# A change to a kernel

A Trainium2 kernel in raw Bass. Each change is traced through the code before it is run; then its result is given, and at the end why.

## The inputs

From the reference program:

~~~python
D_MODEL = 1024
BATCH = 1
SEQ = 128
DEPTH = 2
DEC_BATCH = 1
DEC_SEQ = 256
PAST_LEN = 128
GRID_W = 64
NA_HEADS = 8
NA_HEAD_DIM = 64
NA_WIDTH = NA_HEADS * NA_HEAD_DIM
WIN_R = 8
WIN_C = 16
NA_QB = WIN_C
NA_KBW = 2 * WIN_C
CTX_QBLOCK = 128
NEG_INF = -1e30
RET_HEADS = 4
RET_DK = 64
RET_DV = 128
RET_QK_WIDTH = RET_HEADS * RET_DK
RET_V_WIDTH = RET_HEADS * RET_DV
RET_CHUNK = 64
RET_GN_EPS = 1e-5
ROPE_BASE = 10000.0
RWKV_HEADS = 8
RWKV_N = 64
RWKV_WIDTH = RWKV_HEADS * RWKV_N
RWKV_LORA_W = 64
RWKV_LORA_A = 64
RWKV_LORA_G = 128
RWKV_DECAY_SCALE = 0.606531
RWKV_GN_EPS = 64e-5
RWKV_SIZES = (RWKV_WIDTH, RWKV_WIDTH, RWKV_WIDTH, RWKV_LORA_W, RWKV_LORA_W, RWKV_LORA_A, RWKV_LORA_A, RWKV_LORA_G)
RWKV_SHIFT_WIDTH = 3 * RWKV_WIDTH + 2 * RWKV_LORA_W + 2 * RWKV_LORA_A + RWKV_LORA_G
N_BRANCH = 3
BRANCH_WIDTH = 512
P_IN = 3 * NA_WIDTH + 2 * RET_QK_WIDTH + 2 * RET_V_WIDTH + RWKV_SHIFT_WIDTH + N_BRANCH * D_MODEL
PEER_HEADS = 8
PEER_NKEYS = 128
~~~

The reference program's inputs, by name, type and shape:

~~~text
x_prompt: float32 [1, 128, 1024]
x_sample: float32 [1, 256, 1024]
cache_na_k: float32 [1, 2, 8, 128, 64]
cache_na_v: float32 [1, 2, 8, 128, 64]
state_ret: float32 [1, 2, 2, 4, 64, 128]
state_rwkv: float32 [1, 2, 2, 8, 64, 64]
c: float32 [1, 1024]
c_ctx: float32 [1024]
w_mod: float32 [2, 1024, 6144]
b_mod: float32 [2, 6144]
w_in: float32 [2, 1024, 8064]
na_rpb: float32 [2, 8, 15, 31]
ret_decay_logit: float32 [2, 2, 4]
ret_gn_w: float32 [2, 512]
ret_gn_b: float32 [2, 512]
rwkv_mu: float32 [2, 1920]
rwkv_w0: float32 [2, 2, 512]
rwkv_w_up: float32 [2, 2, 64, 512]
rwkv_a0: float32 [2, 2, 512]
rwkv_a_up: float32 [2, 2, 64, 512]
rwkv_g_up: float32 [2, 128, 512]
rwkv_k_k: float32 [2, 512]
rwkv_k_a: float32 [2, 512]
rwkv_r_k: float32 [2, 8, 64]
rwkv_gn_w: float32 [2, 512]
rwkv_gn_b: float32 [2, 512]
w_br: float32 [2, 3, 512, 1024]
w_out: float32 [2, 1024, 1024]
ln_a_g: float32 [2, 1024]
ln_a_b: float32 [2, 1024]
ln_f_g: float32 [2, 1024]
ln_f_b: float32 [2, 1024]
peer_wq: float32 [2, 1024, 1024]
peer_keys: float32 [2, 8, 2, 128, 64]
peer_u: float32 [2, 16384, 1024]
peer_v: float32 [2, 16384, 1024]
~~~

## The kernel

This version passes the check below. Parts that the changes do not touch are left out, as marked.

~~~python
from contextlib import ExitStack
import numpy as np
import concourse.bass as bass
from concourse import mybir
ALU = mybir.AluOpType
ACT = mybir.ActivationFunctionType
F32 = mybir.dt.float32
U32 = mybir.dt.uint32
BF16 = mybir.dt.bfloat16
X_AXIS = mybir.AxisListType.X
P = 128
D = 1024
KT = D // P
DEPTH = 2
NT = 3
T = NT * P
# ... lines 17 to 19 left out
HN = 8
# ... lines 21 to 33 left out
Q_NA, K_NA, V_NA, Q_RT, K_RT, V_RT, G_RT, R_RW, K_RW, V_RW, W_RW, A_RW, GL_RW = (
    0, 4, 8, 12, 14, 16, 20, 24, 28, 32, 36, 37, 38)
NZ = 39
# ... lines 37 to 45 left out
def shape_constants():
    p = np.arange(P)
    parts = {}
    parts["ident"] = np.eye(P)
    parts["iota"] = np.tile(np.arange(P), (P, 1))
    parts["headsum"] = (p[:, None] // 64 == p[None, :] // 64)
# ... lines 52 to 54 left out
    partner = np.where(first, p + 16, p - 16)
    swap = np.zeros((P, P))
    swap[partner, p] = np.where(first, -1.0, 1.0)
    parts["swap"] = swap
    pos = np.arange(256)
    freqs = (1.0 / (10000.0 ** (np.arange(16, dtype=np.float32) / np.float32(16)))).astype(np.float32)
    axis_pos = np.where(half[:, None] == 0, pos[None] // GRID_W, pos[None] % GRID_W).astype(np.float32)
    ang = (axis_pos * freqs[within % 16][:, None]).astype(np.float32)
    parts["cos"] = np.cos(ang)
    parts["sin"] = np.sin(ang)
    cq, ck = p % GRID_W, np.arange(GRID_W)
    start = np.clip(cq - WIN_C // 2, 0, GRID_W - WIN_C)
    rel = ck[None] - start[:, None]
    parts["window"] = np.where((rel >= 0) & (rel < WIN_C), 0.0, -1e30)
    diff = (p[None, :] - p[:, None]).astype(np.float32)
    parts["dist"] = np.abs(diff)
    parts["tri_f"] = diff >= 0
    parts["tri_b"] = diff <= 0
    parts["far_f"] = P + diff
    parts["far_b"] = P - diff
    parts["age_f"] = np.tile(pos + 1.0, (P, 1))
    parts["age_b"] = np.tile(256.0 - pos, (P, 1))
    parts["left"] = np.stack([127.0 - p, 1.0 * p], 1)
    s = (p % C)[:, None]
    t = np.arange(C)[None]
    parts["before"] = np.concatenate([s < t, s > t], 1)
    parts["upto"] = np.concatenate([s <= t, s >= t], 1)
    lv = []
    for j in range(LEVELS):
        b = 1 << j
        same = (s // (2 * b)) == (t // (2 * b))
        lv += [same & (s // b % 2 == 0) & (t // b % 2 == 1), same & (s // b % 2 == 1) & (t // b % 2 == 0)]
# ... lines 87 to 92 stand in the diff
        cols.append(np.asarray(v, np.float32))
        where[k] = slice(n, n + v.shape[1])
        n += v.shape[1]
    return np.ascontiguousarray(np.concatenate(cols, 1)), where
CONSTS, WHERE = shape_constants()
def build(nc, a, out):
    y_prompt, y_sample, new_na_k, new_na_v, new_state_ret, new_state_rwkv = out
    ctx = ExitStack()
    with ctx:
# ... lines 102 to 104 left out
        def sem(name):
            if name not in sems:
                sems[name] = ctx.enter_context(nc.semaphore(name))
            return sems[name]
        const = sb("const", [P, WHERE["reverse"].start])
        X = sb("X", [P, NT, D])
        hT = sb("hT", [P, KT, T])
        gate = sb("gate", [P, 2, NSEQ, D])
        lnp = sb("lnp", [P, 2, D])
        ring = sb("ring", [P, 2, RING])
        arena = sb("arena", [P, 28672])
        modT = sb("modT", [P, 32, NSEQ])
        silT = sb("silT", [P, 16])
        par = sb("par", [P, NPAR])
        stat = sb("stat", [P, 40])
        decl = sb("decl", [P, 48])
        small = sb("small", [P, 72])
        ps = [ctx.enter_context(nc.psum_tensor(f"ps{i}", [P, 512], F32)) for i in range(6)]
        ps67 = ctx.enter_context(nc.psum_tensor("ps67", [P, 1024], F32))
        ps += [ps67[:, 0:512], ps67[:, 512:1024]]
        def K(name):
            return const[:, WHERE[name]]
        def area(at, n, **kw):
            v = arena[:, at:at + n]
            return v.rearrange(kw.pop("r"), **kw) if kw else v
        ident = K("ident")
        TL = T
        ZT = arena[:, 0:NZ * TL].rearrange("p (z t) -> p z t", t=TL)
        oT = arena[:, NZ * TL:(NZ + 12) * TL].rearrange("p (b z t) -> p b z t", b=3, t=TL)
        TMP = (NZ + 12) * TL
        block = ctx.enter_context(nc.Block())
        chain = {"dve": 0, "act": 0}
        def linker(eng, key):
            def link(ins):
                chain[key] += 1
                ins.then_inc(sem(key + "_chain"), 1)
                eng.wait_ge(sem(key + "_chain"), chain[key])
            return link
# ... lines 143 to 149 left out
        def act_root(act, v):
            turns["act"] += 1
            act.wait_ge(sem("square_ready"), turns["act"])
            nc.scalar.activation(v, v, ACT.Sqrt).then_inc(sem("root_ready"), 1)
        NCHUNK = 12 + 10 + 6 + 3 + 2 + 2
        def chunk_source(l, c):
            if c < 12:
                return a["w_mod"][l].rearrange("(k p) n -> p k n", p=P)[:, :, 512 * c:512 * (c + 1)], KT, 512
            c -= 12
            w_in = a["w_in"][l].rearrange("(k p) n -> p k n", p=P)
            if c < 10:
                w = 512 if c < Z_FULL else NZ * P - 512 * Z_FULL
                return w_in[:, :, 512 * c:512 * c + w], KT, w
            c -= 10
            if c < 6:
                return w_in[:, :, GATE_COL + 512 * c:GATE_COL + 512 * (c + 1)], KT, 512
# ... lines 166 to 171 left out
            return w[l].rearrange("(k p) n -> p k n", p=P)[:, :, 512 * c:512 * (c + 1)], KT, 512
# ... lines 173 to 176 left out
        def chunk_here(eng, l, c):
            n = chunk_no(l, c)
            eng.wait_ge(sem(f"chunk_in{n % 2}"), 16 * (n // 2 + 1))
            _, k, w = chunk_source(l, c)
            return slot(n, k, w)
        def chunk_released(eng, n):
            l, c = divmod(n, NCHUNK)
            if c < 12:
                eng.wait_ge(sem("mod_mm"), 12 * l + c + 1)
            elif c < 22:
                eng.wait_ge(sem("proj"), NZ * l + min(4 * (c - 12) + 4, NZ))
            elif c < 28:
                eng.wait_ge(sem("gate_mm"), 24 * l + 4 * (c - 22) + 4)
# ... lines 190 to 196 stand in the diff
        row_no = [arena[:, 16256 + P * t:16256 + P * (t + 1)].bitcast(U32) for t in range(NT)]
        row_dot, row_gelu, row_g, row_w = ([arena[:, at + P * t:at + P * (t + 1)] for t in range(NT)]
                                           for at in (16640, 17024, 17408, 17792))
        diag = [arena[:, 18176 + P * b:18176 + P * (b + 1)] for b in range(4)]
        product = [arena[:, 18688 + D * b:18688 + D * (b + 1)] for b in range(2)]
        NBUF = 4
        urow = [arena[:, 20736 + D * b:20736 + D * (b + 1)] for b in range(NBUF)]
        vrow = [arena[:, D * b:D * (b + 1)] for b in range(NBUF)]
        NROW = NT * P
        GROUP = 16
        LAG = 32
        STAGE = TMP
        crow = area(STAGE, 128)
        prow = area(STAGE + 128, 128)
        bmod = area(STAGE + 256, 6144)
# ... lines 212 to 219 left out
        NB = TMP
# ... lines 221 to 230 left out
        def ln_rows(pool, l, g, b, which):
            n = 2 * l + which
            if which == 0:
                pool.wait_ge(sem("rw_gate"), l + 1)
            else:
                pool.wait_ge(sem("x_done"), n * NT)
            pool.dma_start(lnp[:, 0, :], a[g][l:l + 1, :].to_broadcast([P, D])).then_inc(sem("ln_in"), 16)
            pool.dma_start(lnp[:, 1, :], a[b][l:l + 1, :].to_broadcast([P, D])).then_inc(sem("ln_in"), 16)
        mrow = area(STAGE + 256 + 6144, 1024, r="p (b n) -> p b n", b=2)
        sil_tmp = area(STAGE + 256 + 6144 + 1024, 32)
        def pe_cond(pe):
            pe.wait_ge(sem("const_in"), 16)
            pe.wait_ge(sem("c_in"), 32)
            nc.tensor.transpose(ps[0][:, 0:16], crow[0:16, :], ident[0:16, 0:16]).then_inc(sem("cond_T"), 1)
# ... lines 245 to 247 left out
        def dve_cond(dve):
            dve.wait_ge(sem("cond_sig"), 1)
            nc.vector.tensor_tensor(silT[:, :].rearrange("p (k s) -> p s k", s=2),
# ... lines 251 to 253 left out
        def pe_mod(pe, l):
            if l == 0:
                pe.wait_ge(sem("cond_sil"), 1)
            pe.wait_ge(sem("param_in"), 16 * (len(PARAMS) + 2) * (l + 1))
            if l:
                pe.wait_ge(sem("peer_res"), 6 * l)
            nc.tensor.transpose(ps[4][:, 0:NPAR], prow[0:NPAR, :], ident[0:NPAR, 0:NPAR]).then_inc(sem("par_T"), 1)
            def finish(c):
                pe.wait_ge(sem("mod_row"), 12 * l + c + 1)
                if c >= 2:
                    pe.wait_ge(sem("mod_out"), 12 * l + c - 1)
                part = c // 2
                dst = ps[2 + c % 2]
# ... lines 267 to 286 stand in the diff
            finish(11)
        def dve_mod(dve, l):
# ... lines 289 to 300 stand in the diff
        def dve_mod_out(dve, l, c):
            dve.wait_ge(sem("mod_spread"), 12 * l + c + 1)
            part = c // 2
# ... lines 304 to 308 left out
            else:
                j = (0, 1, None, 2, 3)[part]
                nc.vector.tensor_scalar(modT[:, 8 * j + 4 * (c % 2):8 * j + 4 * (c % 2) + 4, :],
                                        ps[2 + c % 2][:, 0:8].rearrange("p (z s) -> p z s", s=2),
                                        1.0 if j % 2 else 0.0, None, ALU.add).then_inc(sem("mod_out"), 1)
        XN = TMP
        def xnorm(t):
            return area(XN + D * (t % 2), D)
        def dve_layer_norm(dve, link, dst, src):
            for i in range(2):
                nc.vector.bn_stats(stat[:, 6 * i:6 * i + 6], src[:, 512 * i:512 * (i + 1)]).then_inc(sem("dve_chain"), 1)
                chain["dve"] += 1
            dve.wait_ge(sem("dve_chain"), chain["dve"])
            rsqrt(dve, link, nc.vector.bn_aggr(stat[:, 12:14], stat[:, 0:12]), stat[:, 13:14], EPS, ALU.add)
            return nc.vector.tensor_scalar(dst, src, stat[:, 12:13], stat[:, 13:14], ALU.subtract, ALU.mult)
# ... lines 324 to 339 stand in the diff
                for hh in range(2):
                    q = 2 * t + hh
# ... lines 342 to 358 stand in the diff
                    act.wait_ge(sem("norm_T"), 6 * n + q + 1)
# ... lines 360 to 369 stand in the diff
            pe.wait_ge(sem("h_ready"), 6 * (2 * l + 1))
            if l == 0:
                pe.wait_ge(sem("mod_out"), 12)
            for z in range(NZ):
                c, j = divmod(z, 4)
                if j == 0:
                    w = chunk_here(pe, l, 12 + c)
# ... lines 377 to 381 left out
                for k in range(KT):
                    ins = nc.tensor.matmul(ps[6 + z % 2][:, 0:T], w[:, k, P * j:P * (j + 1)], hT[:, k, :],
                                           start=(k == 0), stop=(k == KT - 1))
# ... lines 385 to 415 left out
        def pe_bias(pe, l, half):
# ... lines 417 to 419 left out
            for i in range(4):
                at = NB + 512 * (4 * half + i)
                ins = nc.tensor.matmul(ps[i][:, :], reverse, arena[:, at:at + 512], start=True, stop=True)
            ins.then_inc(sem("bias_turned"), 1)
        def dve_bias(dve, l, half):
            dve.wait_ge(sem("bias_turned"), 2 * l + half + 1)
            for i in range(4):
                at = NB + 512 * (4 * half + i)
                ins = nc.vector.tensor_tensor(arena[:, at:at + 512].rearrange("p (a b) -> p a b", b=GRID_W),
                                              ps[i][:, :].rearrange("p (a b) -> p a b", b=GRID_W),
                                              K("window").rearrange("p (o b) -> p o b", o=1).to_broadcast([P, 8, GRID_W]),
                                              ALU.add)
            ins.then_inc(sem("bias_ready"), 1)
        def z_ready(eng, l, tiles=NZ):
            n = NZ * l + tiles
            eng.wait_ge(sem("z_act"), (n + 1) // 2)
            eng.wait_ge(sem("z_dve"), n // 2)
# ... lines 437 to 439 left out
        def pool_na(pool, l):
            pool.wait_ge(sem("mod_out"), 12 * (l + 1))
            pool.wait_ge(sem("norm_T"), 6 * (2 * l + 1))
# ... lines 443 to 448 left out
            for h in range(HN):
                for tq in range(2):
                    for r in range(2):
                        at = ((l * HN + h) * 15 + 7 - (2 * tq + r)) * 31 + 15 - 63
                        pool.dma_start(bias[64 * r:64 * r + 64, 2 * h + tq, :].rearrange("p (a b) -> p a b", a=4),
                                       bass.AP(rpb.tensor, at, [[1, 64], [31, 4], [1, 64]])).then_inc(sem("bias_in"), 16)
# ... lines 455 to 460 left out
        def pe_na_start(pe, l):
# ... lines 462 to 464 left out
            for z in range(4):
                ins = nc.tensor.transpose(ps[0][:, P * z:P * (z + 1)], ckin[:, P * z:P * (z + 1)], ident)
            ins.then_inc(sem("na_T"), 1)
            for t in range(NT):
                for z in range(4):
                    ins = nc.tensor.transpose(ps[1 + t][:, P * z:P * (z + 1)], ZT[:, V_NA + z, P * t:P * (t + 1)], ident)
# ... lines 471 to 474 left out
        def pe_na_step(pe, l, n):
# ... lines 476 to 500 left out
            if m >= 0:
# ... lines 502 to 505 left out
                dst = ps[3 + (h // 2) % 2][64 * (h % 2):64 * (h % 2) + 64, P * t:P * (t + 1)]
# ... lines 507 to 513 left out
        def act_na_start(act, l):
            for i, dst in enumerate([ckT.rearrange("p z t -> p (z t)"), vtok[:, 0, :], vtok[:, 1, :], vtok[:, 2, :], ktok0]):
                act.wait_ge(sem("na_T"), 5 * l + i + 1)
                nc.scalar.activation(dst, ps[i][:, :], ACT.Copy).then_inc(sem("na_tok"), 1)
# ... lines 518 to 597 left out
        def pe_ret(pe, l):
# ... lines 599 to 626 left out
            for t in range(NT):
                bank = ps[(6, 7, 0)[t]]
                for h in range(RH):
                    rows = slice(64 * (h % 2), 64 * (h % 2) + 64)
                    dst = bank[:, P * h:P * (h + 1)]
# ... lines 632 to 637 left out
                    for j in range(2):
                        at = 512 * h + 256 * j + i
# ... lines 640 to 706 left out
        def dve_ret(dve, link, l):
# ... lines 708 to 719 left out
            kk = ZT[:, K_RT:K_RT + 2, :]
            nc.vector.tensor_scalar(kk, kk, DH ** -0.5, None, ALU.mult).then_inc(sem("ret_rope"), 1)
# ... lines 722 to 770 left out
        ZW = T * 4
# ... lines 772 to 785 left out
        def unit(i):
            at = 4 * ZW + 512 * i if i < 12 else (TMP + 5 * ZW + 512 * (i - 12) if i < 14 else W_RW * T)
# ... lines 788 to 804 left out
        def dve_shift(dve, link, l, z):
# ... lines 806 to 808 left out
            nc.vector.tensor_tensor(shift[:, 1:T - 1], v[:, 0:T - 2], v[:, 2:T], ALU.add).then_inc(sem("rw_sides"), 1)
# ... lines 810 to 817 left out
        def pool_rwkv(pool, l):
            if l:
                pool.wait_ge(sem("x_done"), 2 * l * NT)
# ... lines 821 to 896 left out
        def pe_rwkv_step(pe, l, m, chunks):
# ... lines 898 to 913 left out
            def v_at(d, z, rows):
                at = 256 * (1 - d if swapped else d) + 64 * z
# ... lines 916 to 1031 left out
        def dve_rwkv(dve, link, l):
# ... lines 1033 to 1042 left out
            for d in range(2):
# ... lines 1044 to 1050 left out
                else:
# ... lines 1052 to 1055 left out
                    nc.vector.tensor_tensor(w_LW, w_L, w_LW, ALU.add).then_inc(sem("rw_L"), 1)
                nc.vector.tensor_tensor(w_B[d], w_kk, w_E, ALU.mult)
                for z in range(4):
                    ins = nc.vector.tensor_scalar(w_K[d][:, z, :], w_E[:, z, :], -1.0, pcol("rwkv_k_a", z), ALU.add, ALU.mult)
                link(ins)
                link(nc.vector.scalar_tensor_tensor(flat(w_K[d]), flat(w_K[d]), 1.0, flat(k_), ALU.add, ALU.mult))
# ... lines 1062 to 1079 left out
            def wide(v):
                return v.rearrange("p (g o) -> p g o", o=1).to_broadcast([P, 24, C])
            link(nc.vector.tensor_reduce(w_tot, w_Og, X_AXIS, ALU.add))
# ... lines 1083 to 1085 left out
            link(nc.vector.tensor_reduce(w_tot, w_sq, X_AXIS, ALU.add))
            rsqrt(dve, link, nc.vector.tensor_scalar(w_tot, w_tot, 1.0 / C, None, ALU.mult), w_tot, RWKV_EPS, ALU.add)
# ... lines 1088 to 1094 left out
            link(nc.vector.tensor_tensor(w_E, w_E, w_N, ALU.add))
# ... lines 1096 to 1099 left out
        def dve_rwkv_step(dve, link, l, m, chunks):
# ... lines 1101 to 1106 left out
                nc.vector.tensor_tensor(part(u_G, d), scores(2 + d, 0), both("before", d), ALU.mult)
# ... lines 1108 to 1114 left out
            def masked(j):
                for d in range(2):
                    lv = K("levels")[:, P * j + 64 * d:P * j + 64 * d + 64].rearrange("p (o t) -> p o t", o=1)
                    nc.vector.tensor_tensor(part(u_Ms[j % 2], d), part(u_A, d), lv.to_broadcast([P, 4, 64]), ALU.mult)\
                        .then_inc(sem("rw_M"), 1)
            eye = K("eye64").rearrange("p (o t) -> p o t", o=1).to_broadcast([P, 4, 64])
            masked(0)
            for j in range(LEVELS):
# ... lines 1123 to 1126 left out
                for d in range(2):
                    def bank(at, d=d):
                        return ps[d][:, at:at + 256].rearrange("p (z t) -> p z t", z=4)
# ... lines 1130 to 1144 left out
            for d in range(2):
                o = w_Oc[:, chunks[d], :]
                link(nc.vector.tensor_tensor(o, o, ps[4][:, 256 * d:256 * (d + 1)], ALU.add))
            dve.wait_ge(sem("rw_S"), m + 1)
            link(nc.vector.tensor_tensor(u_X, u_S, ps[5][:, :], ALU.add))
            for d in range(2):
                e = w_ends[:, d, :, chunks[d]].rearrange("p (z o) -> p z o", o=1).to_broadcast([P, 4, 64])
                ins = nc.vector.tensor_tensor(part(u_S, d), part(u_X, d), e, ALU.mult)
            ins.then_inc(sem("rw_state"), 1)
            dve.wait_ge(sem("rw_state"), m + l + 1 + (1 if m % NS >= 2 else 0))
# ... lines 1155 to 1161 stand in the diff
                    w = chunk_here(pe, l, 22 + z // 4)
                if z == 0:
                    pe.wait_ge(sem("rw_affine"), l + 1)
                if z >= 4:
                    pe.wait_ge(sem("gate_act"), 24 * l + z - 3)
                for k in range(KT):
                    ins = nc.tensor.matmul(ps[z % 4][:, 0:T], w[:, k, P * (z % 4):P * (z % 4) + P], hT[:, k, :],
                                           start=(k == 0), stop=(k == KT - 1))
                ins.then_inc(sem("gate_mm"), 1)
            pe.wait_ge(sem("rw_done"), l + 1)
            for b in range(3):
                w = chunk_here(pe, l, 28 + b)
                for z in range(8):
# ... lines 1175 to 1177 left out
                    for k in range(4):
                        ins = nc.tensor.matmul(ps[4 + n % 4][:, 0:T], w[:, k, P * z:P * (z + 1)], oT[:, b, k, :],
                                               start=(k == 0), stop=(k == 3))
# ... lines 1181 to 1202 stand in the diff
                dve.wait_ge(sem("branch_mm"), 24 * l + n + 1)
                dve.wait_ge(sem("gate_act"), 24 * l + n + 1)
                bank = ps[4 + n % 4][:, 0:T]
                if b == 0:
                    nc.vector.tensor_tensor(merged[:, z, :], bank, g_T[:, n, :], ALU.mult).then_inc(sem("branch_dve"), 1)
# ... lines 1208 to 1210 left out
                ins = nc.vector.tensor_tensor(merged[:, z, :], merged[:, z, :], m_tmp[n % 2], ALU.add)
                if b == 2:
                    ins.then_inc(sem("merged"), 1)
# ... lines 1214 to 1223 stand in the diff
            tmp = res_tmp[which][(t + c) % 2]
# ... lines 1225 to 1239 stand in the diff
        sc = arena[:, 5120:11264].rearrange("p (h s t k) -> p h s t k", h=PH, s=2, t=NT)
        top_v = arena[:, 11264:12032].rearrange("p (t s h k) -> p t s h k", t=NT, s=2, h=PH)
        top_i = arena[:, 12032:12800].bitcast(U32).rearrange("p (t s h k) -> p t s h k", t=NT, s=2, h=PH)
# ... lines 1243 to 1247 left out
        cand_all = arena[:, 12800:12800 + UH * NCAND].rearrange("p (h x) -> p h x", h=UH)
        eqs_all = [arena[:, 13344 + 1024 * s:14368 + 1024 * s] for s in range(2)]
        TOP = 15392
        def tops(at, n, dt=F32):
            v = arena[:, TOP + at:TOP + at + n]
# ... lines 1253 to 1264 left out
        def pool_keys(pool, l):
            pool.wait_ge(sem("x_done"), NT * (2 * l + 1))
            pool.dma_start(keys_in.rearrange("p h (s d) -> p h s d", s=2),
                           a["peer_keys"][l].rearrange("h s k d -> k h s d")).then_inc(sem("keys_in"), 16)
        def pe_select(pe, l):
            pe.wait_ge(sem("h_ready"), 6 * (2 * l + 2))
            pe.wait_ge(sem("keys_in"), 16 * (l + 1))
            for h in range(PH):
                ins = nc.tensor.transpose(ps[h // 4][:, P * (h % 4):P * (h % 4) + P], keys_in[:, h, :], ident)
                if h % 4 == 3:
                    ins.then_inc(sem("keys_turned"), 1)
            def query(h):
                w = chunk_here(pe, l, 33 + h // 4)
                if h >= 2:
                    pe.wait_ge(sem("query_act"), 8 * l + h - 1)
                for k in range(KT):
                    ins = nc.tensor.matmul(ps[4 + h % 2][:, 0:T], w[:, k, P * (h % 4):P * (h % 4) + P], hT[:, k, :],
                                           start=(k == 0), stop=(k == KT - 1))
# ... lines 1283 to 1300 left out
        def act_select(act, l):
            act.wait_ge(sem("x_done"), NT * (2 * l + 1))
# ... lines 1303 to 1337 left out
        def pick(link, s, nh):
# ... lines 1339 to 1342 left out
            link(nc.vector.tensor_tensor(
                e4, e4, tif_all[:, s, 0:nh, :].rearrange("p h (o a) -> p h o a", o=1).to_broadcast([P, nh, TOPK, TOPK]),
# ... lines 1345 to 1347 left out
            while n > 1:
                link(nc.vector.tensor_tensor(e3[:, :, 0:n], e3[:, :, 0:n], e3[:, :, n:2 * n], ALU.add))
                yield
                n //= 2
            link(nc.vector.tensor_tensor(ij[:, s, :].rearrange("p (x o) -> p x o", o=1), e3[:, :, 0:1], e3[:, :, 1:2],
                                         ALU.add))
            yield
        def select_unit(dve, link, l, u):
# ... lines 1356 to 1367 left out
            nc.vector.tensor_tensor(
                cand[:, :, 0:FULL * TOPK].rearrange("p h (a b) -> p h a b", a=FULL),
                top_v[:, t, 0, hs, 0:FULL].rearrange("p h (a o) -> p h a o", o=1).to_broadcast([P, nh, FULL, TOPK]),
                top_v[:, t, 1, hs, :].rearrange("p h (o b) -> p h o b", o=1).to_broadcast([P, nh, FULL, TOPK]), ALU.add)
            yield
            link(nc.vector.tensor_tensor(cand[:, :, FULL * TOPK:NCAND], top_v[:, t, 0, hs, FULL:TOPK],
                                         top_v[:, t, 1, hs, 0:1].to_broadcast([P, nh, TOPK - FULL]), ALU.add))
# ... lines 1375 to 1378 left out
            nc.vector.tensor_tensor(f, f, fmax.rearrange("p (h o) -> p h o", o=1).to_broadcast([P, nh, TOPK]),
# ... lines 1380 to 1389 left out
            nc.vector.tensor_tensor(ff_[:, 0, :], ff_[:, 0, :], tail, ALU.add)
            link(nc.vector.tensor_tensor(ff_[:, 1, :], ff_[:, 1, :], tail, ALU.subtract))
            yield
            for s in range(2):
                link(nc.vector.tensor_tensor(
                    eqs_all[s][:, 0:nx * TOPK].rearrange("p (x a) -> p x a", a=TOPK),
                    ff_[:, s, :].rearrange("p (x o) -> p x o", o=1).to_broadcast([P, nx, TOPK]),
                    K("iota")[:, 0:TOPK].rearrange("p (o a) -> p o a", o=1).to_broadcast([P, nx, TOPK]),
# ... lines 1398 to 1401 left out
            link(nc.vector.scalar_tensor_tensor(ij[:, 0, :], ij[:, 0, :], float(NKEYS), ij[:, 1, :], ALU.mult, ALU.add))
            yield
            nc.vector.tensor_scalar(row_no[t][:, TOPK * h0:TOPK * (h0 + nh)], ij[:, 0, :], float(l * NKEYS * NKEYS),
                                    None, ALU.add).then_inc(sem("chosen"), 1)
            yield
        def dve_softmax(dve, link, l, u):
# ... lines 1408 to 1411 left out
            link(nc.vector.tensor_reduce(fsum, f, X_AXIS, ALU.add))
            link(nc.vector.reciprocal(fsum, fsum))
            link(nc.vector.tensor_tensor(row_g[t][:, TOPK * h0:TOPK * (h0 + nh)].rearrange("p (h k) -> p h k", h=nh), f,
                                         fsum.rearrange("p (h o) -> p h o", o=1).to_broadcast([P, nh, TOPK]), ALU.mult))
        u_rows = a["peer_u"].rearrange("l e d -> (l e) d")
        v_rows = a["peer_v"].rearrange("l e d -> (l e) d")
        def pool_rows(pool, l):
            base = NROW * l
            for n in range(NROW + LAG):
                if n < NROW:
                    t, k = divmod(n, P)
                    if n in UNIT_AT:
                        pool.wait_ge(sem("chosen"), NUNIT * l + UNIT_AT.index(n) + 1)
                    if n >= NBUF:
                        pool.wait_ge(sem("u_used"), base + n - NBUF + 1)
                    pool.indirect_dma_start(urow[n % NBUF], None, u_rows,
                                            bass.IndirectOffsetOnAxis(ap=row_no[t][:, k:k + 1], axis=0))\
                        .then_inc(sem(f"u_in{n % NBUF}"), 16)
                m = n - LAG
                if m >= 0:
                    t, k = divmod(m, P)
                    if m == 0:
                        pool.wait_ge(sem("score_act"), 16 * (l + 1))
                    if m >= NBUF:
                        pool.wait_ge(sem("v_used"), base + m - NBUF + 1)
                    pool.indirect_dma_start(vrow[m % NBUF], None, v_rows,
                                            bass.IndirectOffsetOnAxis(ap=row_no[t][:, k:k + 1], axis=0))\
                        .then_inc(sem(f"v_in{m % NBUF}"), 16)
        def row_here(eng, which, l, n):
            per = NROW // NBUF
            eng.wait_ge(sem(f"{which}_in{n % NBUF}"), 16 * (per * l + n // NBUF + 1))
# ... lines 1443 to 1448 stand in the diff
                dve.wait_ge(sem("row_gelu"), groups * l + c + 1)
                nc.vector.tensor_tensor(row_w[t][:, cols], row_gelu[t][:, cols], row_g[t][:, cols], ALU.mult)\
                    .then_inc(sem("row_w"), 1)
            for _ in select_unit(dve, link, l, 0):
                pass
            for n in range(NROW):
                t, k = divmod(n, P)
# ... lines 1456 to 1461 left out
                if n >= 2:
                    dve.wait_ge(sem("u_used"), base + n - 1)
                nc.vector.tensor_tensor_reduce(product[n % 2].rearrange("p (c d) -> p c d", c=2),
                                               urow[n % NBUF].rearrange("p (c d) -> p c d", c=2), h_bank, 1.0, 0.0, ALU.mult, ALU.add,
# ... lines 1466 to 1469 left out
                    dve_softmax(dve, link, l, u)
                if n % GROUP == 4 and n > GROUP:
                    weigh(n // GROUP - 1)
# ... lines 1473 to 1479 stand in the diff
                t, k = divmod(GROUP * c, P)
                cols = slice(k, k + GROUP)
                if GROUP * c in UNIT_AT:
# ... lines 1483 to 1485 left out
                act.wait_ge(sem("u_used"), NROW * l + GROUP * (c + 1))
                nc.scalar.activation(row_gelu[t][:, cols], row_dot[t][:, cols], ACT.Gelu).then_inc(sem("row_gelu"), 1)
            gelu(0)
            for c in range(groups):
# ... lines 1490 to 1492 left out
                for n in range(GROUP * c, GROUP * (c + 1)):
                    t, k = divmod(n, P)
                    if n >= 4:
# ... lines 1496 to 1501 stand in the diff
            for hh in range(2):
# ... lines 1503 to 1517 stand in the diff
            pe.wait_ge(sem("h_ready"), 6 * (2 * l + 2))
            pe_token_rows(pe, l, 0)
            pe_select(pe, l)
            pe_rows(pe, l)
# ... lines 1522 to 1535 stand in the diff
            sp.dma_start(X[:, 0, :], a["x_prompt"][0]).then_inc(sem("x_in"), 16)
            sp.dma_start(X[:, 1:3, :], a["x_sample"][0].rearrange("(t p) d -> p t d", p=P)).then_inc(sem("x_in"), 16)
            for l in range(DEPTH):
# ... lines 1539 to 1545 left out
        def _(pool):
            pool.dma_start(crow[0:8, :], a["c_ctx"].rearrange("(k p) -> k p", p=P)).then_inc(sem("c_in"), 16)
            pool.dma_start(crow[8:16, :], a["c"][0].rearrange("(k p) -> k p", p=P)).then_inc(sem("c_in"), 16)
            for l in range(DEPTH):
                if l:
                    pool.wait_ge(sem("u_used"), NROW * l)
                for nm, n in PARAMS:
                    pool.dma_start(prow[PAR[nm]:PAR[nm] + n, :], par_srcs[nm](l)).then_inc(sem("param_in"), 16)
                for s in range(2):
                    pool.dma_start(bmod[s:s + 1, :], a["b_mod"][l:l + 1, :]).then_inc(sem("param_in"), 16)
# ... lines 1556 to 1566 left out
            pool.wait_ge(sem("x_done"), 2 * DEPTH * NT)
            pool.dma_start(y_prompt[0], X[:, 0, :]).then_inc(sem("stored"), 16)
            pool.dma_start(y_sample[0].rearrange("(t p) d -> p t d", p=P), X[:, 1:3, :]).then_inc(sem("stored"), 16)
# ... lines 1570 to 1583 left out
        def _(act):
            link = linker(act, "act")
# ... lines 1586 to 1595 left out
        def _(dve):
            link = linker(dve, "dve")
            dve_cond(dve)
            for l in range(DEPTH):
                dve_mod(dve, l)
                dve_norm(dve, link, 2 * l)
                dve_proj(dve, link, l)
# ... lines 1603 to 1609 stand in the diff
       "rwkv_g_up", "rwkv_k_k", "rwkv_k_a", "rwkv_r_k", "rwkv_gn_w", "rwkv_gn_b", "w_br", "w_out", "ln_a_g", "ln_a_b",
       "ln_f_g", "ln_f_b", "peer_wq", "peer_keys", "peer_u", "peer_v"]
OUTS = [(1, 128, 1024), (1, 256, 1024), (1, 2, 8, 128, 64), (1, 2, 8, 128, 64), (1, 2, 2, 4, 64, 128), (1, 2, 2, 8, 64, 64)]
def kernel(**inputs):
# ... lines 1614 to 1617 left out
    for name in INS + ["consts"]:
        x = CONSTS if name == "consts" else np.ascontiguousarray(inputs[name])
# ... lines 1620 to 1625 left out
~~~

## The check

Each version is built for the chip and then run in the instruction-level simulator with its race detector on. The run must end, and the outputs must be finite and agree with the reference within bounds. A version can fail by a data race, a semaphore race, a deadlock, NaN or inf, wrong values, a read of memory that it has not written, or a refusal by the build. The simulator fills memory that was never written with NaN and refuses most reads of bytes that still belong to an earlier tile.

## Change 1, to the kernel above

~~~diff
--- before.py
+++ after.py
@@ -87,6 +87,7 @@
     parts["levels"] = np.concatenate(lv, 1)
     parts["carry"] = np.tile((np.arange(T) % C != 0), (P, 1))
     parts["eye64"] = np.tile(np.eye(C), (2, 1))
+    parts["quarter"] = p[:, None] % 32 == np.arange(2)[None]
     parts["reverse"] = (p[:, None] // 64 == p[None, :] // 64) & (p[:, None] % 64 == 63 - p[None, :] % 64)
     where, cols, n = {}, [], 0
     for k, v in parts.items():
@@ -190,7 +191,7 @@
             elif c < 31:
                 eng.wait_ge(sem("branch_mm"), 8 * (3 * l + c - 28) + 8)
             elif c < 33:
-                eng.wait_ge(sem("out_mm"), NT * (2 * l + c - 31) + NT)
+                eng.wait_ge(sem("out_mm"), 6 * l + c - 31 + 5)
             else:
                 eng.wait_ge(sem("query_mm"), 4 * (2 * l + c - 33) + 4)
         h_bank = ps67[:, :].rearrange("p (c d) -> p c d", c=2)
@@ -267,20 +268,21 @@
                 if part in (2, 5):
                     for s in range(NSEQ):
                         d = dst if s == 0 else ps[5 + c % 2]
-                        ins = nc.tensor.matmul(d[:, :], K("ident")[0:2, s:s + 1].to_broadcast([2, P]),
-                                               mrow[0:2, c % 2, :], start=True, stop=True)
+                        ins = nc.tensor.matmul(d[:, :], K("quarter")[:, s:s + 1].to_broadcast([P, P]),
+                                               mrow[:, c % 2, :], start=True, stop=True)
                 else:
                     for j in range(4):
-                        ins = nc.tensor.transpose(dst[:, 2 * j:2 * j + 2], mrow[0:2, c % 2, P * j:P * (j + 1)],
-                                                  ident[0:2, 0:2])
+                        ins = nc.tensor.matmul(dst[:, 2 * j:2 * j + 2], mrow[:, c % 2, P * j:P * (j + 1)], K("quarter"),
+                                               start=True, stop=True)
                 ins.then_inc(sem("mod_spread"), 1)
             for c in range(12):
                 w = chunk_here(pe, l, c)
                 if c >= 2:
                     pe.wait_ge(sem("mod_row"), 12 * l + c - 1)
                 for k in range(KT):
-                    ins = nc.tensor.matmul(ps[c % 2][0:2, :], silT[:, 2 * k:2 * k + 2], w[:, k, :],
-                                           start=(k == 0), stop=(k == KT - 1))
+                    j = 32 * (k % 4)
+                    ins = nc.tensor.matmul(ps[c % 2][j:j + 2, :], silT[:, 2 * k:2 * k + 2], w[:, k, :],
+                                           start=(k < 4), stop=(k >= 4), tile_position=(0, j))
                 ins.then_inc(sem("mod_mm"), 1)
                 if c:
                     finish(c - 1)
@@ -289,12 +291,16 @@
             dve.wait_ge(sem("param_in"), 16 * (len(PARAMS) + 2) * (l + 1))
             dve.wait_ge(sem("par_T"), l + 1)
             nc.vector.tensor_copy(par[:, :], ps[4][:, 0:NPAR]).then_inc(sem("par_ready"), 1)
+            nc.vector.memset(mrow, 0.0).then_inc(sem("row_clear"), 1)
+            dve.wait_ge(sem("row_clear"), l + 1)
             for c in range(12):
                 dve.wait_ge(sem("mod_mm"), 12 * l + c + 1)
                 if c >= 2:
                     dve.wait_ge(sem("mod_spread"), 12 * l + c - 1)
-                nc.vector.tensor_tensor(mrow[0:2, c % 2, :], ps[c % 2][0:2, :], bmod[0:2, 512 * c:512 * (c + 1)],
-                                        ALU.add).then_inc(sem("mod_row"), 1)
+                nc.vector.tensor_tensor(mrow[0:2, c % 2, :], ps[c % 2][0:2, :], bmod[0:2, 512 * c:512 * (c + 1)], ALU.add)
+                for j in (32, 64, 96):
+                    ins = nc.vector.tensor_copy(mrow[j:j + 2, c % 2, :], ps[c % 2][j:j + 2, :])
+                ins.then_inc(sem("mod_row"), 1)
                 if c:
                     dve_mod_out(dve, l, c - 1)
             dve_mod_out(dve, l, 11)
@@ -324,16 +330,20 @@
         def act_norm_roots(act):
             for t in range(NT):
                 act_root(act, stat[:, 13:14])
+        def dve_norm_tile(dve, n, t):
+            if t == 2:
+                dve.wait_ge(sem("norm_T"), 6 * n + 2)
+            dve_layer_norm(dve, linker(dve, "dve"), xnorm(t), X[:, t, :]).then_inc(sem("normed"), 1)
+            dve.wait_ge(sem("normed"), NT * n + t + 1)
         def dve_norm(dve, link, n):
             if n == 0:
                 dve.wait_ge(sem("x_in"), 32)
             if n % 2 == 0:
                 dve.wait_ge(sem("mod_out"), 12 * (n // 2 + 1))
             for t in range(NT):
-                if t == 2:
-                    dve.wait_ge(sem("norm_T"), 6 * n + 2)
-                dve_layer_norm(dve, link, xnorm(t), X[:, t, :]).then_inc(sem("normed"), 1)
-                dve.wait_ge(sem("normed"), NT * n + t + 1)
+                dve_norm_tile(dve, n, t)
+        def norm_bank(n, q):
+            return ps[4 * (n % 2) + q % 4]
         def pe_norm(pe, n):
             for t in range(NT):
                 pe.wait_ge(sem("normed"), NT * n + t + 1)
@@ -342,17 +352,18 @@
                     if q >= 4:
                         pe.wait_ge(sem("h_ready"), 6 * n + q - 3)
                     for k in range(4):
-                        ins = nc.tensor.transpose(ps[q % 4][:, P * k:P * (k + 1)],
+                        ins = nc.tensor.transpose(norm_bank(n, q)[:, P * k:P * (k + 1)],
                                                   xnorm(t)[:, P * (4 * hh + k):P * (4 * hh + k + 1)], ident)
                     ins.then_inc(sem("norm_T"), 1)
         def act_norm(act, n):
-            act_norm_roots(act)
+            if n % 2 == 0:
+                act_norm_roots(act)
             act.wait_ge(sem("mod_out"), 12 * (n // 2 + 1))
             if n % 2:
                 act.wait_ge(sem("gate_mm"), 24 * (n // 2 + 1))
             elif n:
                 act.wait_ge(sem("tok_T"), 6 * (n // 2))
-            for t in range(NT):
+            def evict(t):
                 s = min(t, 1)
                 for hh in range(2):
                     q = 2 * t + hh
@@ -360,10 +371,20 @@
                     for k in range(4):
                         kk = 4 * hh + k
                         j = 16 * (n % 2)
-                        ins = nc.scalar.activation(hT[:, kk, P * t:P * (t + 1)], ps[q % 4][:, P * k:P * (k + 1)],
+                        ins = nc.scalar.activation(hT[:, kk, P * t:P * (t + 1)], norm_bank(n, q)[:, P * k:P * (k + 1)],
                                                    ACT.Identity, bias=modT[:, j + kk, s:s + 1],
                                                    scale=modT[:, j + 8 + kk, s:s + 1])
                     ins.then_inc(sem("h_ready"), 1)
+            for t in range(NT):
+                if n % 2:
+                    act_root(act, stat[:, 13:14])
+                    act_root(act, stat[:, 13:14])
+                    if t:
+                        evict(t - 1)
+                else:
+                    evict(t)
+            if n % 2:
+                evict(NT - 1)
         def out_wait(eng, q, act_sem, dve_sem):
             eng.wait_ge(sem(act_sem if q % 2 == 0 else dve_sem), q // 2 + 1)
         def pe_proj(pe, l):
@@ -1155,7 +1176,7 @@
         g_T = arena[:, 0:24 * T].rearrange("p (z t) -> p z t", t=T)
         merged = arena[:, 24 * T:32 * T].rearrange("p (z t) -> p z t", t=T)
         m_tmp = [arena[:, TMP + T * b:TMP + T * (b + 1)] for b in range(2)]
-        res_tmp = [[arena[:, at + 512 * b:at + 512 * (b + 1)] for b in range(2)] for at in (TMP + 1024, 0)]
+        res_tmp = [[arena[:, at + 512 * b:at + 512 * (b + 1)] for b in range(2)] for at in (TMP + 2048, 27136)]
         def pe_merge(pe, l):
             for z in range(24):
                 if z % 4 == 0:
@@ -1181,22 +1202,22 @@
                     ins.then_inc(sem("branch_mm"), 1)
             pe.wait_ge(sem("merged"), 8 * (l + 1))
             pe.wait_ge(sem("gate_act"), 24 * (l + 1))
-            for c in range(2):
-                w = chunk_here(pe, l, 31 + c)
-                for t in range(NT):
-                    n = NT * c + t
-                    if n >= 4:
-                        pe.wait_ge(sem("res_dve"), 6 * l + n - 3)
-                    for k in range(KT):
-                        ins = nc.tensor.matmul(ps[n % 4][:, :], merged[:, k, P * t:P * (t + 1)], w[:, k, :],
-                                               start=(k == 0), stop=(k == KT - 1))
-                    ins.then_inc(sem("out_mm"), 1)
+            for n in range(6):
+                t, c = divmod(n, 2)
+                if t == 0:
+                    w_half = [None, None] if c == 0 else w_half
+                    w_half[c] = chunk_here(pe, l, 31 + c)
+                if n >= 4:
+                    pe.wait_ge(sem("res_dve"), 6 * l + n - 3)
+                for k in range(KT):
+                    ins = nc.tensor.matmul(ps[n % 4][:, :], merged[:, k, P * t:P * (t + 1)], w_half[c][:, k, :],
+                                           start=(k == 0), stop=(k == KT - 1))
+                ins.then_inc(sem("out_mm"), 1)
         def act_merge(act, l):
             act.wait_ge(sem("rw_done"), l + 1)
             for z in range(24):
                 act.wait_ge(sem("gate_mm"), 24 * l + z + 1)
                 nc.scalar.activation(g_T[:, z, :], ps[z % 4][:, 0:T], ACT.Sigmoid).then_inc(sem("gate_act"), 1)
-            act_norm_roots(act)
         def dve_merge(dve, link, l):
             for n in range(24):
                 b, z = divmod(n, 8)
@@ -1214,10 +1235,12 @@
                 else:
                     link(ins)
             for n in range(6):
-                c, t = divmod(n, NT)
+                t, c = divmod(n, 2)
                 dve.wait_ge(sem("out_mm"), 6 * l + n + 1)
                 dve_residual(dve, link, ps[n % 4], 0, t, c, "res_dve", 6 * l + n + 1)
-            dve_out_norm(dve, link, l, 0)
+                if c == 1:
+                    dve_out_norm(dve, link, l, 0, t)
+                    dve_norm_tile(dve, 2 * l + 1, t)
         def dve_residual(dve, link, bank, which, t, c, done, value):
             cols = slice(512 * c, 512 * (c + 1))
             x = X[:, t, cols]
@@ -1225,15 +1248,14 @@
             nc.vector.tensor_tensor(tmp, bank[:, :], gate[:, which, min(t, 1), cols], ALU.mult).then_inc(sem(done), 1)
             dve.wait_ge(sem(done), value)
             link(nc.vector.scalar_tensor_tensor(x, x, ALPHA, tmp, ALU.mult, ALU.add))
-        def dve_out_norm(dve, link, l, which):
+        def dve_out_norm(dve, link, l, which, t):
             n = 2 * l + which
-            for t in range(NT):
-                link(dve_layer_norm(dve, link, X[:, t, :], X[:, t, :]))
-                if t == 0:
-                    dve.wait_ge(sem("ln_in"), 32 * (n + 1))
-                link(nc.vector.tensor_tensor(X[:, t, :], X[:, t, :], lnp[:, 0, :], ALU.mult))
-                nc.vector.tensor_tensor(X[:, t, :], X[:, t, :], lnp[:, 1, :], ALU.add).then_inc(sem("x_done"), 1)
-                dve.wait_ge(sem("x_done"), NT * n + t + 1)
+            link(dve_layer_norm(dve, link, X[:, t, :], X[:, t, :]))
+            if t == 0:
+                dve.wait_ge(sem("ln_in"), 32 * (n + 1))
+            link(nc.vector.tensor_tensor(X[:, t, :], X[:, t, :], lnp[:, 0, :], ALU.mult))
+            nc.vector.tensor_tensor(X[:, t, :], X[:, t, :], lnp[:, 1, :], ALU.add).then_inc(sem("x_done"), 1)
+            dve.wait_ge(sem("x_done"), NT * n + t + 1)
         q_T = arena[:, 0:8 * T].rearrange("p (h t) -> p h t", t=T)
         keys_in = arena[:, 3072:4096].rearrange("p (h x) -> p h x", h=PH)
         keys_T = arena[:, 4096:5120].rearrange("p (h k) -> p h k", h=PH)
@@ -1443,6 +1465,12 @@
         def dve_rows(dve, link, l):
             base = NROW * l
             groups = NROW // GROUP
+            def finish_tile(t):
+                dve.wait_ge(sem("v_used"), base + P * (t + 1))
+                for c in range(2):
+                    n = 2 * t + c
+                    dve_residual(dve, link, row_acc(t)[c], 1, t, c, "peer_res", 6 * l + n + 1)
+                dve_out_norm(dve, link, l, 1, t)
             def weigh(c):
                 t, k = divmod(GROUP * c, P)
                 cols = slice(k, k + GROUP)
@@ -1473,7 +1501,10 @@
                 if n == UNIT_AT[u] + TOPK * UNITS[u][2] - 8:
                     for _ in ahead:
                         pass
+                if t and k == LAG + 8:
+                    finish_tile(t - 1)
             weigh(groups - 1)
+            finish_tile(NT - 1)
         def act_rows(act, l):
             groups = NROW // GROUP
             def gelu(c):
@@ -1496,6 +1527,9 @@
                         act.wait_ge(sem("v_used"), NROW * l + n - 3)
                     nc.scalar.activation(diag[n % 4], ident, ACT.Copy, scale=row_w[t][:, k:k + 1])\
                         .then_inc(sem("diag"), 1)
+                    if t and k == 3:
+                        act_root(act, stat[:, 13:14])
+            act_root(act, stat[:, 13:14])
         def pe_token_rows(pe, l, t):
             if t:
                 pe.wait_ge(sem("u_used"), NROW * l + P * t)
@@ -1503,15 +1537,19 @@
                 for k in range(4):
                     ins = nc.tensor.transpose(h_bank[:, hh, P * k:P * (k + 1)], hT[:, 4 * hh + k, P * t:P * (t + 1)], ident)
                 ins.then_inc(sem("tok_T"), 1)
+        def row_acc(t):
+            return ps[2 * (t % 2):2 * (t % 2) + 2]
         def pe_rows(pe, l):
             for n in range(NROW):
                 t, k = divmod(n, P)
                 if k == P - LAG and t < NT - 1:
                     pe_token_rows(pe, l, t + 1)
+                if t == 2 and k == 0:
+                    pe.wait_ge(sem("peer_res"), 6 * l + 2)
                 pe.wait_ge(sem("diag"), NROW * l + n + 1)
                 row_here(pe, "v", l, n)
                 for c in range(2):
-                    ins = nc.tensor.matmul(ps[2 * t + c][:, :], diag[n % 4], vrow[n % NBUF][:, 512 * c:512 * (c + 1)],
+                    ins = nc.tensor.matmul(row_acc(t)[c][:, :], diag[n % 4], vrow[n % NBUF][:, 512 * c:512 * (c + 1)],
                                            start=(k == 0), stop=(k == P - 1))
                 ins.then_inc(sem("v_used"), 1)
         def pe_peer(pe, l):
@@ -1522,14 +1560,8 @@
         def act_peer(act, l):
             act_select(act, l)
             act_rows(act, l)
-            act_norm_roots(act)
         def dve_peer(dve, link, l):
             dve_rows(dve, link, l)
-            dve.wait_ge(sem("v_used"), NROW * (l + 1))
-            for n in range(6):
-                t, c = divmod(n, 2)
-                dve_residual(dve, link, ps[n], 1, t, c, "peer_res", 6 * l + n + 1)
-            dve_out_norm(dve, link, l, 1)
         @block.sync
         def _(sp):
             sp.dma_start(const[:, :], a["consts"][:, 0:WHERE["reverse"].start]).then_inc(sem("const_in"), 16)
@@ -1603,7 +1635,6 @@
                 dve_ret(dve, link, l)
                 dve_rwkv(dve, link, l)
                 dve_merge(dve, link, l)
-                dve_norm(dve, link, 2 * l + 1)
                 dve_peer(dve, link, l)
 INS = ["x_prompt", "x_sample", "cache_na_k", "cache_na_v", "state_ret", "state_rwkv", "c", "c_ctx", "w_mod", "b_mod", "w_in",
        "na_rpb", "ret_decay_logit", "ret_gn_w", "ret_gn_b", "rwkv_mu", "rwkv_w0", "rwkv_w_up", "rwkv_a0", "rwkv_a_up",
~~~

### Trace

1. The hunks in order:
   - `quarter` adds two const columns.
   - `chunk_released` changes the `out_mm` targets.
   - `pe_mod` spreads K over four column tiles and contracts 128 rows of `mrow`.
   - `dve_mod` adds a memset (`row_clear`) and three copies.
   - `dve_norm_tile` and `norm_bank` put odd norms on banks 4..7.
   - `act_norm` interleaves roots and evictions.
   - `res_tmp` moves to TMP+2048 and 27136.
   - The out matmuls become tile-major, and `dve_merge` normalises each tile at once.
   - `finish_tile`, the act roots in `act_rows` and `row_acc` change the peer accumulators.
   - Old tail blocks are removed from `act_merge`, `act_peer`, `dve_peer` and the DVE main loop.

2. Space. Taking six levels, the const columns before `reverse` come to 3716, so 14864 B. X and hT take 24576, gate 16384, lnp 8192, ring (RING=4096 for KT x 512) 32768, arena 114688, modT+silT+stat+decl+small 960. `par` is at most 512, since `prow` has NPAR rows. The total is at most 212944 B, against about 208 KiB. Rounding const to 14880 gives 212960. The 8 added bytes fit. `quarter` precedes `reverse`, so the const DMA fills it.

3. Column tiles. k=0..3 write partitions 0, 32, 64, 96 with start; k=4..7 add onto the same four. Does one start clear another group's bits? The Trainium skill's PSUM page measures the zero region as bank x written quadrants, so four quadrants are four separate groups. `tile_position=(0,j)` matches the output start partition, with K=128 and M=2.

4. Are all 128 rows of `mrow` defined? `nc.vector.memset(mrow, 0.0)` covers both slots, and DVE waits `row_clear` at l+1. Rows 0:2 then get bank+bias, and rows 32, 64, 96 (two each) get copies. `quarter[p,s]` is 1 where p%32==s, so it sums exactly the four partials of sequence s; other rows contribute zero. The bias enters once. The four matmuls replacing the transposes yield [128,2] with the same layout.

5. Slot reuse: at c=2 PE waits `mod_row` 12l+1, carried by the last copy of c=0, so bank 0 has been read. DVE at c=2 waits `mod_spread` 12l+1. At c=11 the targets are 12l+10 on each side. `mrow` is arena 25984..27008; `bmod` ends at 25984 and `sil_tmp` begins at 27008. For l=1 the memset follows `par_T`, which follows `peer_res` 6. It now touches all partitions, and any late store DMA from that range stands in lines left out.

6. Chunks 31 and 32. With t,c = divmod(n,2), chunk 31 is last used at n=4 (count 6l+5) and chunk 32 at n=5 (6l+6). The targets `6 * l + c - 31 + 5` give 5 and 6. Two chunks held together fill two slots. Chunk 33 needs only the release of 31, and both half-weights are waited at t=0. Closed.

7. Merge banks. n=4 reuses ps[0] after `res_dve` 6l+1, and n=5 ps[1] after 6l+2. Odd-norm transposes go to ps[4..7]. Their earlier readers are DVE branch multiplies, finished before `merged` 8(l+1), which PE awaits. Residual reads are in ps[0..3], hence disjoint. q=4,5 wait `h_ready` for q=0,1.

8. Do the interleaved roots lock up? DVE issues two roots per tile, one for the output norm and one for the next norm. Act does roots 1,2, roots 3,4, evict(0), roots 5,6, evict(1), evict(2). DVE tile 2 waits `norm_T` 6n+2, which needs only PE's transposes of tile 0. PE reaches those after out_mm n=5, which needs `res_dve` 6l+2, already given at tile 0. evict(0) also needs tile 0 only. hT is safe to overwrite after `gate_mm` 24. Six squares meet six roots.

9. Buffers of the merge. m_tmp 19584..20352 and xnorm 19584..21632 overlap, but the m_tmp reads precede `merged`, hence `out_mm`, hence the first xnorm write. res_tmp[0] is 21632..22656, past xnorm. Would the old TMP+1024 place matter? It lay inside xnorm(1), and the move takes it clear. res_tmp[1] is 27136..28160, clear of vrow 0..4096 and urow up to 24832. It overlaps units 12 and 13 at 27264..28288, used by the rwkv stage. Their compute users end with `rw_done`; whether a store DMA reads them is in left-out lines.

10. Peer tile 0. DVE calls `finish_tile(0)` after row 168 and waits `v_used` base+128. v row 127 is issued at pool trip 159, needing `u_used` 156. Weights of group 7 come from weigh(7) at n=132. All are behind DVE. `ln_in` 32(n+1) must have been issued before `pool_rows`; that pool order is left out and unchanged.

11. The act root at row 131 blocks act until DVE reaches 168. Can DVE get there? u row 168 is issued after v row 135, which waits `v_used` base+132, meaning PE rows 0..131. Diag 131 is emitted before the root, since `act_root` follows the activation at k=3. So the chain just closes. weigh(9) at n=164 needs gelu(9), called before the group 8 diags with `u_used` 160. weigh(10) comes at 180, after the finish. Same distances for tile 1: root at 259, finish at 296, v row 263 waits 260. The final root follows diag 383 and meets `finish_tile(2)`. A softmax does fall between root and finish (n=144, for the unit at row 128), but its Exp is in gelu(8), which act issues before the root; lines 1466 to 1469 are left out.

12. `row_acc`: tiles 0 and 2 share ps[0], ps[1]; tile 1 has ps[2], ps[3]. Before row 256 PE waits `peer_res` 6l+2, incremented by the multiplies reading ps[0] and ps[1] in `finish_tile(0)`. While DVE reads tile 0's banks PE is in ps[2..3]. For tile 1's read PE is in ps[0..1]. At l=1 `pe_mod` waits `peer_res` 6 before ps[0]. Closed.

13. Removed waits. The `v_used` NROW wait moves into `finish_tile(2)`. `x_done` keeps the values NT*n+t+1 in order, and `pool_keys` waits all three of the merge norm. keys_in 3072..4096 lies in g_T, whose last reads precede that. Square and root counts stay even: six in the merge stage, three in the peer stage, three in the even norm.

14. Nothing printed breaks. The riskiest new dependency is the act root inside the row loop, closed by diag 131 preceding the root while u row 168 needs only `v_used` 132. What remains open is hidden DMA reads of 25984..28160 and the pool's `ln_in` order. The forecast is that the version passes.

Verdict before the run: it passes the check (chance of passing: 76 in 100).

### Result

The version passed the check. It also gave the right result on a Trainium2 chip.

## Why change 1 passed

A near version failed with a data race:

~~~text
RaceCondition: Single-core race (core 0)
WRITE(arena) without proper synchronization with prior op WRITE(arena) that updates param_in to 368, but this WRITE only waited on param_in >= 192. The prior op is SDMA packets on SWDGE queue 0 (qPoolDynamic) engines 0,1,2,3,4,5,6,7,8,9,10,11,12,13,14,15 (#859 on engine 0).
Prior Instruction I-3370 :  PL DMACopy out=[dt.float32@arena_set+19840:[[28672, 1], [384, 16], [1, 384]]] in=[dt.float32@in_b_mod_set+6144:[[384, 16], [1, 1], [1, 384]]] queue=qPoolDynamic mode=Copy oob_is_err=True cce_op=AluOpType.bypass single_packet=False ant_dge_precooked=False  update:S[param_in]+=16
[cut]
~~~

From that version to this one:

~~~diff
--- before.py
+++ after.py
@@ -1177,5 +1177,5 @@
         merged = arena[:, 24 * T:32 * T].rearrange("p (z t) -> p z t", t=T)
         m_tmp = [arena[:, TMP + T * b:TMP + T * (b + 1)] for b in range(2)]
-        res_tmp = [[arena[:, at + 512 * b:at + 512 * (b + 1)] for b in range(2)] for at in (TMP + 2048, 24832)]
+        res_tmp = [[arena[:, at + 512 * b:at + 512 * (b + 1)] for b in range(2)] for at in (TMP + 2048, 27136)]
         def pe_merge(pe, l):
             for z in range(24):
~~~

The easiest place to break is the scratch for the peer residuals. `finish_tile` now runs those of tiles 0 and 1 inside the row loop and those of tile 2 right after it, so `res_tmp[1]` must avoid `vrow` (0..4096), `urow` (20736..24832), and the next layer's parameters.

At l=1 the pool waits only `pool.wait_ge(sem("u_used"), NROW * l)` before loading `bmod`, arena 19840..25984. `finish_tile(NT - 1)` comes after the last `u_used` increment, so nothing orders its scratch writes against those loads. In the passing version `for at in (TMP + 2048, 27136)` puts the scratch at 27136..28160, past `bmod`, `mrow` (to 27008) and `sil_tmp` (to 27040).

The near version had 24832. That is just past `urow` but inside `bmod`. The message names the load: arena+19840, source `in_b_mod_set+6144`, raising `param_in` to 368. With 192 per layer, 368 is the eleventh of layer 1's twelve, the first `bmod` row. The later write had waited only for 192, layer 0's count. It is not named; likely it is the DVE `tensor_tensor(tmp, ...)` of tile 2 into 24832..25856.

The deciding rule, an engine's write to bytes that a DMA also writes needs an ordering wait, comes from the message; the addresses come from the code.

The trace in hindsight. The forecast was right. Step 9 came nearest to the deciding point but closed it only in part: it tested 27136..28160 against `vrow`, `urow` and the units, not against the printed `bmod` prefetch. Step 5 had the needed end, 25984, and did not use it there. Step 14 likewise left only hidden DMA reads and the `ln_in` order open. Steps 5, 9, 10 and 11 leaned on left-out lines: store DMAs, pool order, the call of `gelu`, the softmax positions. The clean run settles for the simulator the doubts about races on 25984..28160, the `ln_in` order and the lock-up around `act_root`.

To carry over. When scratch moves or its use shifts earlier or later in a shared arena, compare its range with every buffer live then, including next-layer DMA prefetches released by an earlier semaphore such as `u_used`.
